# A change to a kernel

A Trainium2 kernel in raw Bass. Each change is traced through the code before it is run; then its result is given, and at the end why.

## The inputs

From the reference program:

~~~python
D_MODEL = 1024
BATCH = 1
SEQ = 512
DEPTH = 1
DEC_BATCH = 1
DEC_SEQ = 64
PAST_LEN = 512
CHUNK = 64
N_META = 16
RET_HEADS = 4
RET_DK = 64
RET_DV = 128
SWA_HEADS = 8
SWA_KV_HEADS = 2
SWA_HD = 64
WINDOW = 128
ROPE_THETA = 10000.0
N_GROUPS = 4
EXPERTS_PER_GROUP = 8
N_EXPERTS = N_GROUPS * EXPERTS_PER_GROUP
TOP_K_IN_GROUP = 2
EXPERT_FF = 256
EPS = 1e-6
NEG_INF = -1e30
RET_Q = RET_HEADS * RET_DK
RET_V = RET_HEADS * RET_DV
SWA_Q = SWA_HEADS * SWA_HD
SWA_KV = SWA_KV_HEADS * SWA_HD
MIX_WIDTH = RET_V + SWA_Q
IN_WIDTH = 2 * RET_Q + 2 * RET_V + SWA_Q + 2 * SWA_KV
SPLIT_POINTS = (RET_Q, 2 * RET_Q, 2 * RET_Q + RET_V, 2 * RET_Q + 2 * RET_V,
                2 * RET_Q + 2 * RET_V + SWA_Q, 2 * RET_Q + 2 * RET_V + SWA_Q + SWA_KV)
kernel_name = "hymba_retention_swa_hmoe_stream_step"
_drawn_inputs = setup_inputs
def setup_inputs(seed: int = 0) -> dict:
    key = jax.random.key(seed)
    ks = jax.random.split(key, 20)
    def nrm(k, shape, scale):
        return jax.random.normal(k, shape, jnp.float32) * scale
    return {
        "x_prompt": nrm(ks[0], (BATCH, SEQ, D_MODEL), 1.0),
        "x_sample": nrm(ks[1], (DEC_BATCH, DEC_SEQ, D_MODEL), 1.0),
        "cache_ret_state": nrm(ks[2], (DEPTH, DEC_BATCH, RET_HEADS, RET_DK, RET_DV), 0.1),
        "cache_swa_k": nrm(ks[3], (DEPTH, DEC_BATCH, WINDOW, SWA_KV_HEADS, SWA_HD), 1.0),
        "cache_swa_v": nrm(ks[4], (DEPTH, DEC_BATCH, WINDOW, SWA_KV_HEADS, SWA_HD), 1.0),
        "meta_tokens": nrm(ks[5], (N_META, D_MODEL), 1.0),
        "norm1_g": 1.0 + nrm(ks[6], (DEPTH, D_MODEL), 0.01),
        "w_in": nrm(ks[7], (DEPTH, D_MODEL, IN_WIDTH), D_MODEL ** -0.5),
        "q_norm_g": 1.0 + nrm(ks[8], (DEPTH, SWA_HD), 0.01),
        "k_norm_g": 1.0 + nrm(ks[9], (DEPTH, SWA_HD), 0.01),
        "ret_norm_g": 1.0 + nrm(ks[10], (DEPTH, RET_V), 0.01),
        "attn_sinks": nrm(ks[11], (DEPTH, SWA_HEADS), 0.5),
        "w_out": nrm(ks[12], (DEPTH, MIX_WIDTH, D_MODEL), MIX_WIDTH ** -0.5),
        "norm2_g": 1.0 + nrm(ks[13], (DEPTH, D_MODEL), 0.01),
        "w_group": nrm(ks[14], (DEPTH, D_MODEL, N_GROUPS), D_MODEL ** -0.5),
        "w_expert": nrm(ks[15], (DEPTH, D_MODEL, N_EXPERTS), D_MODEL ** -0.5),
        "w_gate": nrm(ks[16], (DEPTH, N_EXPERTS, D_MODEL, EXPERT_FF), D_MODEL ** -0.5),
        "w_up": nrm(ks[17], (DEPTH, N_EXPERTS, D_MODEL, EXPERT_FF), D_MODEL ** -0.5),
        "w_down": nrm(ks[18], (DEPTH, N_EXPERTS, EXPERT_FF, D_MODEL), EXPERT_FF ** -0.5),
    }
def setup_inputs(seed=0):
    import zlib
    import numpy as np
    out = dict(_drawn_inputs(seed))
    spreads = {}
    factors = {'norm1_g': 3.028,
     'q_norm_g': 8.0,
     'k_norm_g': 5.223,
     'ret_norm_g': 2.754,
     'attn_sinks': 8.0,
     'norm2_g': 3.124}
    for name, (base, spread) in spreads.items():
        noise = np.random.default_rng([zlib.crc32(name.encode()), seed]).standard_normal(out[name].shape)
        drawn = base * np.exp(spread * noise) if base else spread * noise
        out[name] = __import__('jax').numpy.asarray(drawn.astype(out[name].dtype))
    for name, factor in factors.items():
        out[name] = (out[name] * factor).astype(out[name].dtype)
    return out
~~~

## The kernel

This version passes the check below. Parts that the changes do not touch are left out, as marked.

~~~python
from contextlib import ExitStack
import numpy as np
import concourse.bass as bass
from concourse import mybir
ALU = mybir.AluOpType
ACT = mybir.ActivationFunctionType
F32 = mybir.dt.float32
F32R = mybir.dt.float32r
I32 = mybir.dt.int32
AX_X = mybir.AxisListType.X
P = 128
D = 1024
KD = D // P
SEQ, DEC, NMETA = 512, 64, 16
T_TOK = SEQ + DEC
T_ALL = T_TOK + NMETA
NT = 5
# ... lines 18 to 21 left out
QH, HD = 8, 64
# ... lines 23 to 27 left out
NE = NG * EPG
NPAIR = NE // 2
# ... lines 30 to 35 stand in the diff
EPS = 1e-6
NEG = -1e30
# ... lines 38 to 41 left out
SKV, SQ, RQK, RV, RG = range(5)
RING = 12
# ... lines 44 to 52 left out
ENTRIES = [(SKV, q) for q in range(4)] + [(c, k) for c in range(1, OUT0 + 2) for k in range(KD)]
ENTRY = {e: i for i, e in enumerate(ENTRIES)}
# ... lines 55 to 65 left out
def plan():
    lots = halves()
    at = {x: n for n, x in enumerate(lots)}
    before = [[] for _ in range(len(lots) + 8)]
    after = [[] for _ in range(len(lots) + 8)]
# ... lines 71 to 156 left out
def out_rows(t):
    return P if t < TAIL else DEC
def constants():
    p = np.arange(P)
    at, cols = {}, []
    def put(name, a):
        a = np.asarray(a, np.float32).reshape(P, -1)
        lo = sum(c.shape[1] for c in cols)
        at[name] = (lo, lo + a.shape[1])
        cols.append(a)
    put("ident", np.eye(P))
    put("causal", p[None, :] >= p[:, None])
    put("before", p[:, None] < p[None, :])
    put("ones", np.ones((P, P)))
    put("iota", np.tile(p + 1, (P, 1)))
    pos = np.zeros((NT, P), np.float32)
    for t in range(TAIL):
        pos[t] = NMETA + P * t + p
    pos[TAIL, :DEC] = NMETA + PAST + np.arange(DEC)
    pos[TAIL, DEC:DEC + NMETA] = np.arange(NMETA)
    half = HD // 2
    inv = np.float32(10000.0) ** (-np.arange(half, dtype=np.float32) / np.float32(half))
    ang = pos[:, :, None] * inv
    cos, sin = np.cos(ang), np.sin(ang)
    put("cos", np.concatenate([cos, cos], -1).transpose(1, 0, 2))
    put("sin", np.concatenate([-sin, sin], -1).transpose(1, 0, 2))
    gamma = 1.0 - 2.0 ** (-5.0 - np.arange(RH))
    step = np.stack([p, np.where(p < DEC, p, p - DEC)], 0)[..., None] + 1.0
    q_scale = gamma ** step
    k_scale = gamma ** -step * RDK ** -0.5
    put("ret_scale", np.concatenate([q_scale, k_scale], -1).transpose(1, 0, 2))
    head = 2 * np.arange(2)[None, :] + (p[:, None] >= 64)
    put("decay", np.stack([gamma[head] ** n for n in (P, DEC, NMETA)], 1))
    tok = np.arange(NT)[None, :] * P + p[:, None]
# ... lines 191 to 196 stand in the diff
    step(eng.tensor_scalar(y.bitcast(I32), x.bitcast(I32), -0.5, float(0x5F1FFFF9), ALU.mult, ALU.add))
    step(eng.tensor_tensor(a, y, y, ALU.mult))
    step(eng.tensor_tensor(a, a, x, ALU.mult))
    step(eng.tensor_scalar(a, a, -0.703952253, 0.703952253 * 2.38924456, ALU.mult, ALU.add))
# ... lines 201 to 203 left out
    step(eng.tensor_scalar(a, u, 0.375, -1.25, ALU.mult, ALU.add))
    step(eng.tensor_tensor(a, a, u, ALU.mult))
    step(eng.tensor_scalar(a, a, 1.875, None, ALU.add))
    step(eng.tensor_tensor(y if out is None else out, a, y, ALU.mult))
    return y
def stream_step(nc, consts, x_prompt, x_sample, cache_ret_state, cache_swa_k, cache_swa_v,
                meta_tokens, norm1_g, w_in, q_norm_g, k_norm_g, ret_norm_g, attn_sinks, w_out,
                norm2_g, w_group, w_gate, w_up, w_down,
# ... lines 212 to 218 stand in the diff
    w_out_v = w_out.rearrange("o (k p) n -> p (o k) n", p=P)
    gate_v = w_gate.rearrange("o e (p k) f -> (o e) p (k f)", p=P)
    up_v = w_up.rearrange("o e (p k) f -> (o e) p (k f)", p=P)
    down_v = w_down.rearrange("o e (p j) n -> (o e) p (j n)", p=P)
    with ExitStack() as ctx:
        def sb(name, shape, dt=F32):
            return ctx.enter_context(nc.sbuf_tensor(name, shape, dt))
        def sem(name):
            return ctx.enter_context(nc.semaphore(name))
        cst = sb("cst", [P, NCONST])
        def const(name, rows=P):
            return cst[0:rows, at[name][0]:at[name][1]]
        ident, iota, ones = const("ident"), const("iota"), const("ones")
# ... lines 232 to 235 left out
        with nc.sbuf_tensor("x_sb", [P, NT, D], F32) as x_sb:
            pass
# ... lines 238 to 241 left out
        sb("x_rest", [P, NT * D - DEEP * (4 * P + 2 * KEYS + 4 * P) - 2 * NT * HD])
        g1T = sb("g1T", [P, KD])
        g2_both = sb("g2_both", [P, 2, KD])
# ... lines 245 to 249 left out
        small = sb("small", [P, 160])
# ... lines 251 to 268 left out
        def sba(name, shape, dt=F32):
# ... lines 270 to 298 left out
        mix_hi = sba("mix_hi", [P, 4, T_TOK], F32R)
        mix_lo = sba("mix_lo", [P, 4, T_TOK], F32R)
        w_hi = sba("w_hi", [P, RING, 512], F32R)
        with nc.sbuf_tensor("w_raw", [P, RING, 512], F32) as w_raw:
            pass
        w_lo = sba("w_lo", [P, RING, 512], F32R)
        attn.close()
        xgT = sb("xgT", [P, 2, KD, P])
        xg_flat = xgT[:, :, :, :].rearrange("p u k n -> p (u k n)")
# ... lines 308 to 310 left out
        r4 = sb("r4", [P, NT, NG])
        r4b = sb("r4b", [P, NT, NG])
# ... lines 313 to 318 stand in the diff
        xg = rows
        with nc.sbuf_tensor("row_oh", [P, 2 * NT, P], F32R) as row_oh:
            pass
        y_sb = sb("y_sb", [P, 2, D])
# ... lines 323 to 331 stand in the diff
        tmp_k = glu_flat[:, 0:2 * NT * NE].rearrange("p (k t e) -> p k t e", k=2, t=NT)
        r32 = glu_flat[:, 2 * NT * NE:3 * NT * NE].rearrange("p (t g e) -> p t g e", t=NT, g=NG)
        rank1 = actv[:, 0:NT * NE].rearrange("p (t e) -> p t e", t=NT)
        oh_e = actT[:, :, :].rearrange("p a n -> p (a n)")[:, 0:2 * NT * EPG].rearrange(
# ... lines 336 to 342 left out
        rank_k, row_k, row_l = small[:, 60:70], small[:, 70:80], small[:, 80:90]
        lvl_a, lvl_b, level0 = small[:, 130:140], small[:, 140:150], small[:, 150:151]
        pair_dst = sb("pair_dst", [P, 2 * NT, 2 * NPAIR], F32R)
        wr_k = sb("wr_k", [P, 2, NT, 2])
        idx = sb("idx", [P, 2 * NPAIR], I32)
# ... lines 348 to 350 left out
        most = sb("most", [P, 1])
        most_i = sb("most_i", [P, 1], I32)
# ... lines 353 to 359 stand in the diff
        side3 = side[:, 2, :]
        found = acc[:, NT - 1, :]
        c_in = sem("c_in")
# ... lines 363 to 366 left out
        raw_in = [sem(f"raw_in{s}") for s in range(RING)]
# ... lines 368 to 439 left out
        gu_in = [sem(f"gu_in{s}") for s in range(4)]
        dn_in = [sem(f"dn_in{s}") for s in range(4)]
# ... lines 442 to 446 left out
        xg_ev = sem("xg_ev")
        gu_ps = sem("gu_ps")
# ... lines 449 to 451 left out
        aT_ev = sem("aT_ev")
        y_ps = sem("y_ps")
        y_ev = sem("y_ev")
        y_out = [sem(f"y_out{u}") for u in range(2)]
# ... lines 456 to 467 left out
        L_ye = sem("L_ye")
# ... lines 469 to 472 left out
        L_ips = sem("L_ips")
        L_wrn = sem("L_wrn")
# ... lines 475 to 480 stand in the diff
        STEPS = plan()
        def evicted(j):
# ... lines 483 to 487 left out
        for kind in {x[0] for x in STEPS}:
            for i, x in enumerate(y for y in STEPS if y[0] == kind):
# ... lines 490 to 496 left out
        def _(sp):
            xp = x_prompt.rearrange("o (t p) d -> p (o t) d", p=P)
            def load_x(t):
                if t < TAIL:
                    sp.dma_start(x_sb[:, t, :], xp[:, t, :]).then_inc(x_in[t], 16)
                else:
                    sp.dma_start(x_sb[0:DEC, TAIL, :], x_sample.rearrange("o s d -> (o s) d")).then_inc(x_in[t], 16)
            def load_weights(c, k):
                e = ENTRY[c, k]
                s = e % RING
                if e >= RING:
                    if k < 4:
                        sp.wait_ge(acc_done, NT * (c - 1))
                    else:
                        sp.wait_ge(half_used, c - 1)
# ... lines 512 to 521 left out
                sp.dma_start(dst, src).then_inc(raw_in[s], 16)
            def load_gu_of(p, e):
                for m, v in enumerate((gate_v, up_v)):
                    sp.dma_start(units(gu_unit(p, e) + m, 1)[:, 0, :], v[2 * p + e]).then_inc(gu_in[p % 4], 16)
# ... lines 526 to 528 left out
            def load_dn(p):
                for e in range(2):
                    sp.dma_start(units(dn_unit(p, e), 1)[:, 0, :], down_v[2 * p + e]).then_inc(dn_in[p % 4], 16)
            n_id = at["ident"][1]
            sp.dma_start(cst[:, 0:n_id], consts[:, 0:n_id]).then_inc(id_in, 16)
            load_x(ORDER[0])
            sp.dma_start(x_sb[DEC:DEC + NMETA, TAIL, :], meta_tokens).then_inc(x_in[TAIL], 16)
            sp.dma_start(g1T[:, :], norm1_g.rearrange("o (p k) -> p (o k)", k=KD)).then_inc(id_in, 16)
            for k in range(2):
                load_weights(SKV, k)
            load_x(ORDER[1])
            for k in range(2, 4):
# ... lines 541 to 547 stand in the diff
                for k in range(KD):
# ... lines 549 to 554 stand in the diff
            for t in ORDER:
                load_x(t)
            for k in range(4, KD):
# ... lines 558 to 560 left out
            sp.wait_ge(rm_lo, len(RUNITS))
            sp.wait_ge(rm_hi, len(RUNITS))
            sp.wait_ge(kv_out, 16 * 6)
            sp.wait_ge(st_out, 16 * 4)
            load_gu(0)
            for k in range(4, KD):
                load_weights(OUT1, k)
            load_gu(1)
            load_dn(0)
            sp.wait_ge(acc_done, NJ)
            load_gu(2)
# ... lines 572 to 578 stand in the diff
                    elif e:
                        sp.wait_ge(gu_ps, 1)
                    load_gu_of(p, e)
# ... lines 582 to 593 stand in the diff
                        sp.wait_ge(L_y, it + 1)
                        for e in range(2):
                            for m, v in enumerate((gate_v, up_v, down_v)):
                                sp.dma_start(units(2 * e + m if m < 2 else 4 + e, 1)[:, 0, :],
                                             v[bass.ds(p * 2 + e, 1)].rearrange("o p n -> p (o n)")
# ... lines 599 to 605 stand in the diff
                    row0 = k * T_TOK + P * t
                    sp.dma_start(y_tok(t, k)[0:n, :], y_d[row0:row0 + n, :]).then_inc(yg_in[t], 16)
            yp = y_prompt.rearrange("o (t p) d -> p (o t) d", p=P)
            ys = y_sample.rearrange("o s d -> (o s) d")
            for t in range(NT):
                sp.wait_ge(y_fin, t + 1)
                if t < TAIL:
                    sp.dma_start(yp[:, t, :], x_sb[:, t, :]).then_inc(fin_out, 16)
                else:
                    sp.dma_start(ys, x_sb[0:DEC, t, :]).then_inc(fin_out, 16)
            sp.wait_ge(fin_out, 16 * NT)
        @block.gpsimd
        def _(pool):
            rt = w_router[:, :, :]
            def alone():
                pool.sem_inc(pool_pass, 1)
            pool.dma_start(g2_both[:, :, :], norm2_g).then_inc(g_in, 16)
            pool.dma_start(retgT[:, :], ret_norm_g).then_inc(g_in, 16)
            pool.dma_start(qk_g[:, 0, :], q_norm_g.to_broadcast([P, HD])).then_inc(g_in, 16)
            pool.dma_start(qk_g[:, 1, :], k_norm_g.to_broadcast([P, HD])).then_inc(g_in, 16)
            pool.dma_start(sinks[:, :], attn_sinks.to_broadcast([P, QH])).then_inc(g_in, 16)
            pool.dma_start(w_router[:, :, :], w_group).then_inc(g_in, 16)
            steps = [0]
            def step(ins):
                ins.then_inc(root_step, 1)
                steps[0] += 1
                pool.wait_ge(root_step, steps[0])
            def low(e, b):
                s = e % RING
# ... lines 635 to 637 left out
            def factors(c, t, b):
                cols = qk_cols(c, t) if t is not None else slice(NT * QH, NT * (QH + 2))
# ... lines 640 to 643 left out
                pool.sem_inc(qk_root, 1)
            def ret_root(m, b):
# ... lines 646 to 651 left out
                pool.sem_inc(root_ready, 1)
# ... lines 653 to 661 left out
            def gather(p):
# ... lines 663 to 665 left out
                pool.indirect_dma_start(out=xg[:, u, :], out_offset=None, in_=hn_d,
                                        in_offset=bass.IndirectOffsetOnAxis(ap=idx[:, p:p + 1], axis=0),
                                        bounds_check=T_TOK - 1, oob_is_err=False).then_inc(xg_in[u], 16)
            def scatter(p):
                u = p % 2
                pool.wait_ge(y_ev, p + 1)
                pool.indirect_dma_start(out=y_d, out_offset=bass.IndirectOffsetOnAxis(
                                            ap=idx[:, NPAIR + p:NPAIR + p + 1], axis=0),
                                        in_=y_sb[:, u, :], in_offset=None,
                                        bounds_check=2 * T_TOK - 1, oob_is_err=False).then_inc(y_out[u], 16)
            pool.wait_ge(rows_clear, 1)
            pool.wait_ge(hn_out, 16 * NT)
# ... lines 678 to 684 stand in the diff
            pool.wait_ge(slots_ready, 1)
            n_most = pool.value_load(most_i[0:1, 0:1], min_val=0, max_val=T_TOK)
            with pool.If(n_most > CAP):
                pool.wait_ge(xg_ps, NPAIR)
                with pool.Fori(1, LEVELS) as lv:
                    pool.wait_ge(L_idx, lv)
                    alone()
                    with pool.Fori(0, NPAIR) as p:
# ... lines 693 to 695 left out
                        nc.gpsimd.tensor_copy(idx_now[:, 0, :], idx[:, bass.ds(p, 1)]).then_inc(L_col, 1)
                        nc.gpsimd.tensor_copy(idx_now[:, 1, :], idx[:, bass.ds(p + NPAIR, 1)]).then_inc(L_col, 1)
                        pool.wait_ge(L_col, it * 2 + 2)
                        alone()
                        pool.indirect_dma_start(out=xg[:, 0, :], out_offset=None, in_=hn_d,
                                                in_offset=bass.IndirectOffsetOnAxis(ap=idx_now[:, 0, 0:1], axis=0),
                                                bounds_check=T_TOK - 1, oob_is_err=False).then_inc(L_xg, 16)
                        pool.wait_ge(L_ye, it + 2)
                        alone()
                        pool.indirect_dma_start(out=y_d, out_offset=bass.IndirectOffsetOnAxis(
                                                    ap=idx_now[:, 1, 0:1], axis=0),
                                                in_=y_sb[:, 0, :], in_offset=None,
# ... lines 708 to 713 stand in the diff
            busy = {b: [] for b in range(SIDES)}
            def take(b):
                for s, n in busy[b]:
                    pe.wait_ge(s, n)
            def xT(t, half, b):
# ... lines 719 to 724 left out
                xv = x_sb[0:R, t, :].rearrange("p (q k) -> p k q", k=KD)
# ... lines 726 to 730 left out
            def job(c, t, half, b):
# ... lines 732 to 734 left out
                R = out_rows(t) if out else rows_of(t)
# ... lines 736 to 748 left out
                for kk in range(4 * half, 4 * half + 4):
# ... lines 750 to 752 left out
                    cols = slice(256 * (kk % 2), 256 * (kk % 2) + 256) if c == SKV else slice(0, 512)
# ... lines 754 to 952 left out
            def gate_up(u, at_e, xu):
                for k in range(KD):
                    for e in range(2):
                        l = mm(acc[64 * e:64 * e + 64, u, :].rearrange("p (m f) -> p m f", m=2),
                               xgT[:, xu, k, 64 * e:64 * e + 64], units(at_e[e], 2)[:, :, k * FF:k * FF + FF],
                               start=(k == 0), stop=(k == KD - 1))
# ... lines 959 to 964 left out
            def down(at_e):
                for n in range(2):
                    for j in range(2):
                        for e in range(2):
                            l = mm(acc[64 * e:64 * e + 64, 2 + n, :], actT[:, j, 64 * e:64 * e + 64],
                                   units(at_e[e], 1)[:, 0, j * D + n * 512:j * D + n * 512 + 512],
                                   start=(j == 0), stop=(j == 1))
                return l
            def rows_of_pair(p):
                u = p % 2
                if p:
                    pe.wait_ge(xg_ev, p)
                pe.wait_ge(xg_in[u], p // 2 * 16 + 16)
                rows_T(u).then_inc(xg_ps, 1)
            def gate_up_of(p):
                pe.wait_ge(xg_ev, p + 1)
                pe.wait_ge(gu_in[p % 4], p // 4 * 64 + 64)
                gate_up(p % 2, [gu_unit(p, e) for e in range(2)], p % 2).then_inc(gu_ps, 1)
# ... lines 983 to 988 stand in the diff
                if p:
                    pe.wait_ge(y_ev, p)
                down([dn_unit(p, e) for e in range(2)]).then_inc(y_ps, 1)
            pe.wait_ge(idx_ready, 1)
            rows_of_pair(0)
            pe.wait_ge(xg_in[1], 16)
            rows_T(1, acc[:, 2:4, :]).then_inc(xg_ps, 1)
            gate_up_of(0)
            gate_up_of(1)
            pe.wait_ge(wr_ready, 1)
            find_rows(32, pair_wr, row_oh.bitcast(F32)).then_inc(wr_ps, 1)
# ... lines 1000 to 1017 stand in the diff
                    pe.wait_ge(L_oh, lv)
                    find_rows(0, pair_dst, row_oh)
                    find_rows(32, pair_wr, row_oh.bitcast(F32)).then_inc(L_ips, 1)
                    with pe.Fori(0, NPAIR) as p:
# ... lines 1022 to 1026 left out
                        gate_up(0, (0, 2), 0).then_inc(L_gu, 1)
                        pe.wait_ge(L_act, it + 1)
                        act_T().then_inc(L_at, 1)
# ... lines 1030 to 1035 stand in the diff
            steps = [0]
            def step(ins):
                ins.then_inc(act_step, 1)
                steps[0] += 1
                act.wait_ge(act_step, steps[0])
# ... lines 1041 to 1048 left out
            def xT(t, half, b):
                R = rows_of(t)
                n = nth["xT", t, half]
                if half == 0:
# ... lines 1053 to 1057 left out
                    af(rqk[0:R, 0:2, :].rearrange("p a n -> p (a n)"), x_sb[0:R, t, :], ACT.Square,
                       accum_out=ssq[0:R, t:t + 1]).then_inc(sq_done, 1)
                act.wait_ge(xt_part, n)
                nc.scalar.copy(xT_hi[half][:, :, P * t:P * t + R], part[:, half, :, 0:R]).then_inc(xt_hi, 1)
# ... lines 1062 to 1096 left out
            def high(e, b):
                s = e % RING
                act.wait_ge(raw_in[s], 16 * (e // RING + 1))
                nc.scalar.copy(w_hi[:, s, :], w_raw[:, s, :]).then_inc(hi_done, 1)
# ... lines 1101 to 1115 left out
            def kT(t, b):
# ... lines 1117 to 1120 left out
                nc.scalar.copy(skT[:, P * t:P * t + R], sideA[:, b, 0:R]).then_inc(kT_ev, 1)
# ... lines 1122 to 1152 left out
            def value(i, b):
# ... lines 1154 to 1156 left out
                nc.scalar.copy(mix_hi[:, 2 * g + hh, P * t:P * t + R], sideA[:, b, 0:R]).then_inc(o_hi, 1)
# ... lines 1158 to 1163 left out
            def ret_T(m, b):
# ... lines 1165 to 1167 left out
                nc.scalar.copy(xT_hi_a[:, par:4:2, P * t:P * t + R], part_r[:, m % DEEP, :, 0:R]).then_inc(rm_hi, 1)
# ... lines 1169 to 1174 left out
            def square(n, t, b):
                R = out_rows(t)
# ... lines 1177 to 1180 left out
                if n:
                    act.dma_start(hn_d[P * t:P * t + R, :], x_sb[0:R, t, :]).then_inc(hn_out, 16)
                af(xsq[0:R, :], x_sb[0:R, t, 512 * n:512 * n + 512], ACT.Square,
# ... lines 1184 to 1193 left out
            af(small[:, 20:25], small[:, 25:30], ACT.Exp).then_inc(r_expd, 1)
            af(small[:, 155:156], ident[:, 0:1], ACT.Sigmoid)
            def pair_out(p):
                u = p % 2
                act.wait_ge(y_ps, p + 1)
                if p >= 2:
                    act.wait_ge(y_out[u], p // 2 * 16)
                nc.scalar.copy(y_sb[:, u, :], acc[:, 2:4, :].rearrange("p b n -> p (b n)")).then_inc(y_ev, 1)
            def pair_exp(p):
                act.wait_ge(gu_ps, p + 1)
                if p:
                    act.wait_ge(e_act, p)
# ... lines 1206 to 1220 stand in the diff
                    with act.Fori(0, NPAIR) as p:
                        it = (lv - 1) * NPAIR + p
                        act.wait_ge(L_gu, it + 1)
                        act.wait_ge(L_wrn, it + 1)
                        af(glu[:, 0, :], acc[:, 0, 0:FF], ACT.Sigmoid, scale=wr_now[:, 0, :]).then_inc(L_ex, 1)
                        act.wait_ge(L_y, it + 2)
                        act.wait_ge(L_done, it + 1)
                        nc.scalar.copy(y_sb[:, 0, :], acc[:, 2:4, :].rearrange("p b n -> p (b n)")).then_inc(L_ye, 1)
        @block.vector
        def _(dve):
            tt = nc.vector.tensor_tensor
            ts = nc.vector.tensor_scalar
            stt = nc.vector.scalar_tensor_tensor
            red = nc.vector.tensor_reduce
            steps = [0]
            def step(ins):
                ins.then_inc(dve_step, 1)
                steps[0] += 1
                dve.wait_ge(dve_step, steps[0])
            step(nc.vector.memset(ssq[:, :], 1.0))
            dve.sem_inc(ssq_clear, 1)
            step(nc.vector.memset(ssq_qk[:, :], 1.0))
            step(nc.vector.memset(ssq2[:, :, :], 1.0))
            dve.sem_inc(ssq_clear, 1)
            def xT_low(n):
# ... lines 1246 to 1248 left out
                dst = (slice(None), slice(None), slice(P * t, P * t + R))
                tt(xT_lo[half][dst], part[:, half, :, 0:R], xT_hi[half][dst].bitcast(F32), ALU.subtract
# ... lines 1251 to 1265 left out
            def rows_factor(b):
# ... lines 1267 to 1269 left out
                dve.sem_inc(rstd_ready, 1)
                dve.wait_ge(c_in, 16)
# ... lines 1272 to 1296 left out
            def sums(c, t, b):
                R, nh = rows_of(t), 2 if c == SKV else QH
                dve.wait_ge(raw_sq, nth["sums", c, t])
                red(ssq_qk[0:R, qk_cols(c, t)], h_sq[0:R, 0:nh * HD].rearrange("p (n d) -> p n d", n=nh), AX_X,
                    ALU.add).then_inc(raw_sq_used, 1)
# ... lines 1302 to 1343 left out
            def score(i, b):
# ... lines 1345 to 1358 left out
                tt(v[:, 6:8], sinks[0:R, h:h + 2], v[:, 2:4], ALU.add).then_inc(s_max, 1)
# ... lines 1360 to 1367 left out
            def value(i, b):
# ... lines 1369 to 1372 left out
                tt(mix_lo[:, 2 * g + hh, tok], sideA[:, b, 0:R], mix_hi[:, 2 * g + hh, tok].bitcast(F32),
                   ALU.subtract).then_inc(o_lo, 1)
# ... lines 1375 to 1382 left out
            def ret_scores(m, b):
# ... lines 1384 to 1387 left out
                tt(ret_aT[0:R, m % DEEP, :, 0:R], sideA[0:R, b, 0:2 * P].rearrange("p (j n) -> p j n", j=2)[:, :, 0:R],
                   causal[0:R, 0:R].unsqueeze(1).to_broadcast([R, 2, R]), ALU.mult).then_inc(ra_ev, 1)
            def ret_out(m, b):
# ... lines 1391 to 1404 left out
                ts(ms_r[0:R, q, :], ssq[0:R, 0:2], 1.0 / RDV, EPS, ALU.mult, ALU.add).then_inc(ms_ready, 1)
# ... lines 1406 to 1426 left out
            def ret_T(m, b):
# ... lines 1428 to 1433 left out
                tt(part_r[:, q, :, 0:R], sideA[:, b, 0:2 * P].rearrange("p (j n) -> p j n", j=2)[:, :, 0:R],
                   retgT[:, par:4:2].unsqueeze(2).to_broadcast([P, 2, R]), ALU.mult).then_inc(rm_part, 1)
                dve.wait_ge(rm_hi, m + 1)
                dst = (slice(None), slice(par, 4, 2), slice(P * t, P * t + R))
                tt(xT_lo_a[dst], part_r[:, q, :, 0:R], xT_hi_a[dst].bitcast(F32), ALU.subtract).then_inc(rm_lo, 1)
            def evict(c, t, b):
# ... lines 1440 to 1443 left out
                cols = slice(512 * (c - OUT0), 512 * (c - OUT0) + 512)
                dve.wait_ge(acc_done, j + 1)
                dve.wait_ge(x_in[t], 32 if t < TAIL else 48)
                tt(x_sb[0:R, t, cols], x_sb[0:R, t, cols], acc2[0:R, j % 2, :], ALU.add).then_inc(x2_add, 1)
# ... lines 1448 to 1456 left out
            def logit(n, t, b):
# ... lines 1458 to 1464 left out
                else:
                    tt(logits[0:R, t, :], logits[0:R, t, :], ps, ALU.add).then_inc(lg_ev, 1)
# ... lines 1467 to 1476 left out
            dve.sem_inc(ms2_rdy, 1)
# ... lines 1478 to 1511 left out
            dve.sem_inc(m_ready, 1)
# ... lines 1513 to 1542 left out
            dve.sem_inc(idx_ready, 1)
            def rows_in(p, at=side):
                u = p % 2
                dve.wait_ge(xg_ps, p + 1)
                if p >= 2:
                    dve.wait_ge(gu_ps, p - 1)
                tt(xgT[:, u], at[:, 0:2, :].rearrange("p b (j n) -> p (b j) n", j=4),
                   g2T.unsqueeze(2).to_broadcast([P, KD, P]), ALU.mult).then_inc(xg_ev, 1)
# ... lines 1551 to 1553 left out
            dve.sem_inc(r_exp, 1)
# ... lines 1555 to 1569 left out
            dve.sem_inc(wr_ready, 1)
            dve.sem_inc(slots_ready, 1)
            def rows_of_level(one):
                one(ts(lvl_a[:, :], rank_k[:, :], level0[:, 0:1], None, ALU.subtract))
                one(ts(lvl_b[:, :], lvl_a[:, :], 0.0, None, ALU.is_ge))
                one(stt(out=lvl_b[:, :], in0=lvl_a[:, :], scalar=float(CAP), in1=lvl_b[:, :], op0=ALU.is_lt, op1=ALU.mult))
                one(tt(lvl_a[:, :], lvl_a[:, :], row_k[:, :], ALU.add))
                one(tt(row_l[:, :], lvl_a[:, :], lvl_b[:, :], ALU.mult))
                one(tt(row_oh[:, :, :], iota.unsqueeze(1).to_broadcast([P, 2 * NT, P]),
                       row_l[:, :].unsqueeze(2).to_broadcast([P, 2 * NT, P]), ALU.is_equal))
            def glu_steps(u, wait, scales):
                stt(out=glu[:, 1, :], in0=acc[:, u, 0:FF], scalar=scales[0], in1=glu[:, 0, :],
                    op0=ALU.mult, op1=ALU.mult).then_inc(glu_step, 1)
                dve.wait_ge(glu_step, wait + 1)
                return stt(out=actv[:, :], in0=acc[:, u, FF:2 * FF], scalar=scales[1], in1=glu[:, 1, :],
# ... lines 1585 to 1590 left out
            def actT_in(p):
                dve.wait_ge(aT_ps, p + 1)
                if p:
                    dve.wait_ge(y_ps, p)
                nc.vector.tensor_copy(actT[:, :, :], side3[:, 0:2 * P].rearrange("p (j n) -> p j n", j=2)
                                      ).then_inc(aT_ev, 1)
            rows_in(1, acc[:, 2:4, :])
            dve.wait_ge(wr_ps, 1)
            step(to_wr())
            dve.sem_inc(wr_ev, 1)
            for p in range(NPAIR):
                act_in(p)
# ... lines 1603 to 1612 stand in the diff
                    def one(ins):
                        ins.then_inc(L_step, 1)
                        seen[0] += 1
                        dve.wait_ge(L_step, (lv - 1) * PER_LEVEL + seen[0])
                    one(ts(level0[:, :], level0[:, :], float(CAP), None, ALU.add))
                    rows_of_level(one)
                    assert seen[0] == PER_LEVEL
                    dve.sem_inc(L_oh, 1)
# ... lines 1621 to 1624 left out
                    with dve.Fori(0, NPAIR) as p:
                        it = (lv - 1) * NPAIR + p
                        dve.wait_ge(L_xt, it + 2)
                        tt(xgT[:, 0], side[:, 0:2, :].rearrange("p b (j n) -> p (b j) n", j=4),
                           g2T.unsqueeze(2).to_broadcast([P, KD, P]), ALU.mult).then_inc(L_xe, 1)
                        nc.vector.tensor_copy(wr_now[:, :, :], wr[:, :, bass.ds(p, 1)]).then_inc(L_wrn, 1)
                        dve.wait_ge(L_wrn, it + 1)
                        dve.wait_ge(L_ex, it + 1)
                        glu_steps(0, NPAIR + it, [wr_now[:, c, :] for c in range(2)]).then_inc(L_act, 1)
# ... lines 1634 to 1645 stand in the diff
_OUTS = [(1, SEQ, D), (1, DEC, D), (1, 1, RH, RDK, RDV), (1, 1, WINDOW, 2, HD), (1, 1, WINDOW, 2, HD),
         (1, 1, RH, RDK, RDV), (1, 1, WINDOW, 2, HD), (1, 1, WINDOW, 2, HD)]
def kernel(**inputs):
# ... lines 1649 to 1655 left out
    args.append(nc.dram_tensor("in_consts_dram", table.shape, _mybir.dt.float32, kind="ExternalInput").ap())
    for name in _INS:
        a = _np.ascontiguousarray(inputs[name])
        if name == "norm2_g":
            a = _np.stack([a.reshape(P, KD), a.reshape(KD, P).T], 1)
        if name == "w_group":
            a = _np.concatenate([a[0], _np.asarray(inputs["w_expert"])[0]], 1).reshape(KD, P, NG + NE)
# ... lines 1663 to 1666 left out
        args.append(nc.dram_tensor(f"in_{name}_dram", a.shape, _mybir.dt.from_np(a.dtype), kind="ExternalInput").ap())
    for i, shape in enumerate(_OUTS):
        args.append(nc.dram_tensor(f"out_{i}_dram", shape, _mybir.dt.float32, kind="ExternalOutput").ap())
# ... lines 1670 to 1672 left out
~~~

## The check

Each version is built for the chip and then run in the instruction-level simulator with its race detector on. The run must end, and the outputs must be finite and agree with the reference within bounds. A version can fail by a data race, a semaphore race, a deadlock, NaN or inf, wrong values, a read of memory that it has not written, or a refusal by the build. The simulator fills memory that was never written with NaN and refuses most reads of bytes that still belong to an earlier tile.

## Change 1, to the kernel above

~~~diff
--- before.py
+++ after.py
@@ -30,6 +30,10 @@
 FF = 256
 UNITS_A, UNITS_B = 10, 8
 NUNIT = UNITS_A + UNITS_B
+FIN_UNIT, YTOK_UNIT = 6, 10
+LAST = NPAIR - 1
+YOUT = [16 * (NPAIR // 2), 16 * (NPAIR // 2 - 1)]
+FIN_BANKS = [0, 4, 6, 2, 0]
 CAP = 64
 LEVELS = T_TOK // CAP
 PER_LEVEL = 7
@@ -191,6 +195,7 @@
     dest = np.stack([np.stack([tok, tok + T_TOK * k], -1) for k in range(2)], 1) - FAR
     put("dest", dest)
     put("pair_row1", np.tile(np.arange(NE) % 2 * CAP + 1, (P, 1)))
+    put("zeros", np.zeros((P, D)))
     return np.ascontiguousarray(np.concatenate(cols, 1)), at
 def root_steps(eng, step, x, tmp, out=None):
     u, y, a = tmp[:, 0], tmp[:, 1], tmp[:, 2]
@@ -212,7 +217,7 @@
                 y_prompt, y_sample, ret_prompt, k_prompt, v_prompt, ret_sample, k_sample,
                 v_sample):
     _, at = constants()
-    NCONST = consts.shape[1]
+    NCONST = at["zeros"][0]
     hn_d = nc.dram_tensor("hn_d", [T_TOK, D], F32, kind="Internal").ap()
     y_d = nc.dram_tensor("y_d", [2 * T_TOK, D], F32, kind="Internal").ap()
     w_in_v = w_in.rearrange("o (p k) n -> p (o k) n", p=P)
@@ -313,6 +318,10 @@
         oh_g = sb("oh_g", [P, NT, NG])
         glu = sb("glu", [P, 2, FF])
         glu_flat = glu[:, :, :].rearrange("p a n -> p (a n)")
+        with nc.sbuf_tensor("units_ahead", [P, FIN_UNIT, KD * FF], F32):
+            with nc.sbuf_tensor("y_last", [P, 2, D], F32R) as y_last:
+                with nc.sbuf_tensor("oh_last", [P, NT, P], F32R) as oh_last:
+                    pass
         w_moe_a = sb("w_moe_a", [P, UNITS_A, KD * FF])
         w_moe_b = sb("w_moe_b", [P, UNITS_B, KD * FF])
         rows = sb("rows", [P, 2, D])
@@ -323,9 +332,9 @@
         actv = sb("actv", [P, FF])
         actT = sb("actT", [P, 2, P])
         def gu_unit(p, e):
-            return (0 if p == 0 else 6 * p - 2) + 2 * e
+            return (0 if p == 0 else 6 * p - 2 if p < LAST else 6 * p) + 2 * e
         def dn_unit(p, e):
-            return (6 * p + 8 if p < NPAIR - 1 else 6 * p + 4) + e
+            return (6 * p + 8 if p < LAST - 1 else 6 * p + 4) + e
         def units(i, n):
             i %= NUNIT
             return w_moe_a[:, i:i + n, :] if i < UNITS_A else w_moe_b[:, i - UNITS_A:i - UNITS_A + n, :]
@@ -353,7 +362,7 @@
         w_k = sb("w_k", [P, 2, NT])
         def y_tok(t, k):
             n = 2 * t + k
-            return units(n // 2, 1)[:, 0, n % 2 * D:n % 2 * D + D]
+            return units(YTOK_UNIT + n // 2, 1)[:, 0, n % 2 * D:n % 2 * D + D]
         banks = ctx.enter_context(nc.psum_tensor("banks", [P, 8, 512], F32))
         acc2, sideA = banks[:, 0:2, :], banks[:, 2:8, :]
         acc, side = banks[:, 0:NT, :], banks[:, NT:8, :]
@@ -475,6 +484,14 @@
         L_done = sem("L_done")
         yg_in = [sem(f"yg_in{t}") for t in range(NT)]
         y_fin = sem("y_fin")
+        y_zero = sem("y_zero")
+        yl_hi = sem("yl_hi")
+        yl_lo = sem("yl_lo")
+        oh_fin = sem("oh_fin")
+        fin_ps = sem("fin_ps")
+        y_two = sem("y_two")
+        gu_last, dn_last = raw_in[4:8], raw_in[8:10]
+        raw_all = 16 * (len(ENTRIES) // RING)
         fin_out = sem("fin_out")
         st_out = sem("st_out")
         kv_out = sem("kv_out")
@@ -541,7 +558,7 @@
                 load_weights(SKV, k)
             for t in ORDER[2:]:
                 load_x(t)
-            sp.dma_start(cst[:, n_id:], consts[:, n_id:]).then_inc(c_in, 16)
+            sp.dma_start(cst[:, n_id:], consts[:, n_id:NCONST]).then_inc(c_in, 16)
             for k in range(KD):
                 load_weights(SQ, k)
             for c in (RQK, RV, RG):
@@ -549,6 +566,8 @@
                     load_weights(c, k)
             for k in range(4):
                 load_weights(OUT0, k)
+            for i in range(2 * T_TOK // P):
+                sp.dma_start(y_d[P * i:P * i + P, :], consts[:, NCONST:NCONST + D]).then_inc(y_zero, 16)
             sp.wait_ge(o_lo, len(UNITS))
             sp.wait_ge(o_hi, len(UNITS))
             sp.wait_ge(posted, 3 * NT)
@@ -572,7 +591,7 @@
             for u in range(2):
                 sp.wait_ge(xg_in[u], 16)
             load_dn(1)
-            for p in range(3, NPAIR):
+            for p in range(3, LAST):
                 for e in range(2):
                     if p > 3:
                         sp.wait_ge(gu_ps, p - 2)
@@ -582,12 +601,26 @@
                 if p > 3:
                     sp.wait_ge(y_ps, p - 3)
                 load_dn(p - 1)
-            sp.wait_ge(gu_ps, NPAIR - 2)
-            load_dn(NPAIR - 1)
+            sp.wait_ge(gu_ps, LAST - 2)
+            load_dn(LAST - 1)
+            sp.wait_ge(y_ps, LAST - 3)
+            for q in range(4):
+                ks = slice(2 * q * FF, 2 * q * FF + 2 * FF)
+                for e in range(2):
+                    for m, v in enumerate((gate_v, up_v)):
+                        sp.dma_start(units(gu_unit(LAST, e) + m, 1)[:, 0, ks], v[2 * LAST + e][:, ks]
+                                     ).then_inc(gu_last[q], 16)
+            sp.wait_ge(gu_ps, LAST - 1)
+            for n in range(2):
+                for e in range(2):
+                    dn = units(dn_unit(LAST, e), 1)[:, 0, :].rearrange("p (j n) -> p j n", j=2)
+                    sp.dma_start(dn[:, :, n * 512:n * 512 + 512],
+                                 down_v[2 * LAST + e].rearrange("p (j n) -> p j n", j=2)[:, :, n * 512:n * 512 + 512]
+                                 ).then_inc(dn_last[n], 16)
             sp.wait_ge(slots_ready, 1)
             n_most = sp.value_load(most_i[0:1, 0:1], min_val=0, max_val=T_TOK)
             with sp.If(n_most > CAP):
-                sp.wait_ge(y_ps, NPAIR)
+                sp.wait_ge(y_ps, NPAIR + 1)
                 with sp.Fori(1, LEVELS) as lv:
                     with sp.Fori(0, NPAIR) as p:
                         it = (lv - 1) * NPAIR + p
@@ -599,7 +632,7 @@
                                              ).then_inc(L_w, 16)
                 sp.wait_ge(L_done, NPAIR * (LEVELS - 1) + 1)
             for u in range(2):
-                sp.wait_ge(y_out[u], 8 * NPAIR)
+                sp.wait_ge(y_out[u], YOUT[u])
             for t in range(NT):
                 n = out_rows(t)
                 for k in range(2):
@@ -678,7 +711,8 @@
             pool.wait_ge(idx_ready, 1)
             for p in range(4):
                 gather(p)
-            for p in range(NPAIR):
+            pool.wait_ge(y_zero, 16 * (2 * T_TOK // P))
+            for p in range(LAST):
                 if p + 4 < NPAIR:
                     gather(p + 4)
                 scatter(p)
@@ -708,6 +742,11 @@
                                                 bounds_check=2 * T_TOK - 1, oob_is_err=False).then_inc(L_out, 16)
                         pool.wait_ge(L_out, it * 16 + 16)
                         pool.sem_inc(L_done, 1)
+            for t in range(1, NT):
+                R = out_rows(t)
+                pool.wait_ge(yg_in[t], 32)
+                nc.gpsimd.tensor_tensor(y_tok(t, 0)[0:R, :], y_tok(t, 0)[0:R, :], y_tok(t, 1)[0:R, :], ALU.add
+                                        ).then_inc(y_two, 1)
         @block.tensor
         def _(pe):
             mm = nc.tensor.matmul
@@ -983,6 +1022,35 @@
             def act_T_of(p):
                 pe.wait_ge(e_act, p + 1)
                 act_T().then_inc(aT_ps, 1)
+            def gate_up_last():
+                u = LAST % 2
+                pe.wait_ge(xg_ev, LAST + 1)
+                for k in range(KD):
+                    if k % 2 == 0:
+                        pe.wait_ge(gu_last[k // 2], raw_all + 64)
+                    for e in range(2):
+                        l = mm(acc[64 * e:64 * e + 64, u, :].rearrange("p (m f) -> p m f", m=2),
+                               xgT[:, u, k, 64 * e:64 * e + 64], units(gu_unit(LAST, e), 2)[:, :, k * FF:k * FF + FF],
+                               start=(k == 0), stop=(k == KD - 1))
+                l.then_inc(gu_ps, 1)
+            def down_last():
+                pe.wait_ge(aT_ev, LAST + 1)
+                pe.wait_ge(y_ev, LAST)
+                for n in range(2):
+                    pe.wait_ge(dn_last[n], raw_all + 32)
+                    for j in range(2):
+                        for e in range(2):
+                            l = mm(acc[64 * e:64 * e + 64, 2 + n, :], actT[:, j, 64 * e:64 * e + 64],
+                                   units(dn_unit(LAST, e), 1)[:, 0, j * D + n * 512:j * D + n * 512 + 512],
+                                   start=(j == 0), stop=(j == 1))
+                    l.then_inc(y_ps, 1)
+            def last_rows(i, t, n):
+                R, b = out_rows(t), FIN_BANKS[i] + n
+                pe.wait_ge(yl_hi, n + 1)
+                pe.wait_ge(yl_lo, n + 1)
+                cols = slice(n * 512, n * 512 + 512)
+                mm(banks[0:R, b, :], oh_last[:, t, 0:R], y_last[:, 0, cols], start=True, stop=False)
+                return mm(banks[0:R, b, :], oh_last[:, t, 0:R], y_last[:, 1, cols], start=False, stop=True)
             def down_of(p):
                 pe.wait_ge(aT_ev, p + 1)
                 pe.wait_ge(dn_in[p % 4], p // 4 * 32 + 32)
@@ -1000,18 +1068,22 @@
             rows_of_pair(2)
             act_T_of(0)
             down_of(0)
-            for p in range(2, NPAIR):
-                if p + 1 < NPAIR:
-                    rows_of_pair(p + 1)
+            for p in range(2, LAST):
+                rows_of_pair(p + 1)
                 act_T_of(p - 1)
                 gate_up_of(p)
                 down_of(p - 1)
-            act_T_of(NPAIR - 1)
-            down_of(NPAIR - 1)
+            act_T_of(LAST - 1)
+            down_of(LAST - 1)
+            gate_up_last()
+            act_T_of(LAST)
+            down_last()
             pe.wait_ge(slots_ready, 1)
             n_most = pe.value_load(most_i[0:1, 0:1], min_val=0, max_val=T_TOK)
             with pe.If(n_most > CAP):
-                pe.wait_ge(y_ev, NPAIR)
+                pe.wait_ge(y_ev, LAST)
+                pe.wait_ge(yl_hi, 2)
+                pe.wait_ge(yl_lo, 2)
                 pe.sem_inc(L_xt, 1)
                 pe.sem_inc(L_y, 1)
                 with pe.Fori(1, LEVELS) as lv:
@@ -1030,6 +1102,20 @@
                         pe.wait_ge(L_ae, it + 1)
                         pe.wait_ge(L_ye, it + 1)
                         down((4, 5)).then_inc(L_y, 1)
+                pe.wait_ge(L_ye, NPAIR * (LEVELS - 1) + 1)
+            pe.wait_ge(oh_fin, 1)
+            pe.wait_ge(aT_ev, NPAIR)
+            for n in range(2):
+                for i in range(3):
+                    l = last_rows(i, i, n)
+                    if n:
+                        l.then_inc(fin_ps, 1)
+            for i in (3, 4):
+                if i == 4:
+                    pe.wait_ge(y_fin, 1)
+                for n in range(2):
+                    l = last_rows(i, i, n)
+                l.then_inc(fin_ps, 1)
         @block.scalar
         def _(act):
             af = nc.scalar.activation
@@ -1206,15 +1292,19 @@
                 af(glu[:, 0, :], acc[:, p % 2, 0:FF], ACT.Sigmoid, scale=wr[:, 0, p:p + 1]).then_inc(e_exp, 1)
             act.wait_ge(wr_ev, 1)
             pair_exp(0)
-            for p in range(1, NPAIR):
+            for p in range(1, LAST):
                 pair_exp(p)
                 pair_out(p - 1)
-            pair_out(NPAIR - 1)
+            pair_out(LAST - 1)
+            pair_exp(LAST)
+            for n in range(2):
+                act.wait_ge(y_ps, NPAIR + n)
+                nc.scalar.copy(y_last[:, 0, n * 512:n * 512 + 512], acc[:, 2 + n, :]).then_inc(yl_hi, 1)
             act.wait_ge(slots_ready, 1)
             n_most = act.value_load(most_i[0:1, 0:1], min_val=0, max_val=T_TOK)
             with act.If(n_most > CAP):
-                act.wait_ge(y_out[0], 8 * NPAIR)
-                act.wait_ge(y_out[1], 8 * NPAIR)
+                act.wait_ge(y_out[0], YOUT[0])
+                act.wait_ge(y_out[1], YOUT[1])
                 act.sem_inc(L_ye, 1)
                 act.sem_inc(L_done, 1)
                 with act.Fori(1, LEVELS) as lv:
@@ -1603,10 +1693,20 @@
                 if p + 2 < NPAIR:
                     rows_in(p + 2)
                 actT_in(p)
+                if p == LAST - 1:
+                    step(nc.vector.tensor_copy(small[:, 156:157], idx[:, LAST:NPAIR]))
+                    for t in range(NT):
+                        l = stt(out=oh_last[:, t, :], in0=iota, scalar=float(P * t - 1),
+                                in1=small[:, 156:157].to_broadcast([P, P]), op0=ALU.add, op1=ALU.is_equal)
+                    l.then_inc(oh_fin, 1)
+            for n in range(2):
+                dve.wait_ge(yl_hi, n + 1)
+                tt(y_last[:, 1, n * 512:n * 512 + 512], acc[:, 2 + n, :],
+                   y_last[:, 0, n * 512:n * 512 + 512].bitcast(F32), ALU.subtract).then_inc(yl_lo, 1)
             n_most = dve.value_load(most_i[0:1, 0:1], min_val=0, max_val=T_TOK)
             with dve.If(n_most > CAP):
                 for u in range(2):
-                    dve.wait_ge(y_out[u], 8 * NPAIR)
+                    dve.wait_ge(y_out[u], YOUT[u])
                 with dve.Fori(1, LEVELS) as lv:
                     dve.wait_ge(L_done, (lv - 1) * NPAIR + 1)
                     seen = [0]
@@ -1634,12 +1734,17 @@
                         dve.wait_ge(L_at, it + 1)
                         nc.vector.tensor_copy(actT[:, :, :], side3[:, 0:2 * P].rearrange("p (j n) -> p j n", j=2)
                                               ).then_inc(L_ae, 1)
-            for t in range(NT):
-                R = out_rows(t)
+            for i in range(NT):
+                t, R = i, out_rows(i)
                 dve.wait_ge(yg_in[t], 32)
-                for k in range(2):
+                if t:
+                    dve.wait_ge(y_two, t)
+                for k in range(1 if t else 2):
                     step(tt(x_sb[0:R, t, :], x_sb[0:R, t, :], y_tok(t, k)[0:R, :], ALU.add))
-                dve.sem_inc(y_fin, 1)
+                dve.wait_ge(fin_ps, i + 1)
+                b = FIN_BANKS[i]
+                tt(x_sb[0:R, t, :], x_sb[0:R, t, :], banks[0:R, b:b + 2, :].rearrange("p b n -> p (b n)"), ALU.add
+                   ).then_inc(y_fin, 1)
 _INS = ["x_prompt", "x_sample", "cache_ret_state", "cache_swa_k", "cache_swa_v", "meta_tokens", "norm1_g",
         "w_in", "q_norm_g", "k_norm_g", "ret_norm_g", "attn_sinks", "w_out", "norm2_g", "w_group",
         "w_gate", "w_up", "w_down"]
~~~

### Trace

1. Hunks in order.
   - Constants: `FIN_UNIT`, `YTOK_UNIT`, `LAST`, `YOUT`, `FIN_BANKS`.
   - `constants()`: a trailing `zeros` block, with `NCONST` cut in front of it.
   - SBUF: aliases `y_last` and `oh_last` under `w_moe_a`, and new numbers in `gu_unit`, `dn_unit` and `y_tok`.
   - Six new semaphores. `gu_last` and `dn_last` borrow `raw_in[4:10]`.
   - SP: nine zero fills of `y_d`, split loads of the last pair, new wait counts.
   - Pool: a `y_zero` wait, 15 scatters, adds over `y_tok`.
   - PE: `gate_up_last`, `down_last`, `last_rows`, and an extra `L_ye` wait.
   - ACT: `y_last` high half, `YOUT` waits.
   - DVE: `oh_last`, `y_last` low half, and a final add from PSUM.

2. Constants. There are 32 experts (four groups of eight), so `NPAIR` is 16 and `LAST` 15. `YOUT` is [128, 112]. Scatters 0..14 give slot 0 eight (0,2,..,14) and slot 1 seven, so 128 and 112 are exact totals. `zeros` is put last, so `consts[:, NCONST:NCONST+D]` is the zero block, and `consts[:, n_id:NCONST]` matches the width of `cst`.

3. Do `y_last` and `oh_last` really fall on units 6 and 7? `units_ahead` takes 6 × 8192 = 49152 bytes, `y_last` 8192 (unit 6), `oh_last` 2560 (start of unit 7). Both are released before `w_moe_a` is placed at the same base with 10 units, the aliasing idiom also used for `row_oh`. Peak size stays below `w_moe_a`.

4. Unit reuse at the end, modulo 18.
   - gu11 64..67 → 10..13; dn11 74,75 → 2,3; gu12 70..73 → 16,17,0,1; dn12 → 8,9; gu13 76..79 → 4..7; dn13 86,87 → 14,15; gu14 82..85 → 10..13.
   - dn14 is 88,89 → 16,17, over gu12; `sp.wait_ge(gu_ps, LAST - 2)` = 13 covers gate_up(12).
   - gu15 is 90..93 → 0..3, over gu12 and dn11; `y_ps` ≥ 12 covers down(11).
   - dn15 is 94,95 → 4,5, over gu13; `gu_ps` ≥ 14 covers it.
   - Units 6 and 7 were last read by gate_up(13). `oh_last` is written after `actT_in(14)`, which waits `aT_ps` ≥ 15, later than gate_up(13) on PE; the Trainium skill's TensorE page has matmuls complete in program order. `y_last` waits `y_ps` ≥ 16. No later load targets 6 or 7; the level loop uses units 0..5.

5. Borrowed semaphores. If `OUT0` is 5, as the five names before it suggest (its line is left out), there are 4 + 48 = 52 entries, so 52 // 12 = 4 with remainder 4. Slots 0..3 get five loads, slots 4..11 four. `raw_in[4:10]` therefore rest at 64 = `raw_all`. Each `gu_last[q]` gets 4 × 16, waited at `raw_all + 64`; each `dn_last[n]` gets 2 × 16, waited at +32. Can an early weight wait be met by these? The loads follow `gu_ps` ≥ 13, far behind every weight use, so the order is established.

6. Split load contents. `ks` = 512q..512q+511 holds k = 2q and 2q+1, and PE waits `gu_last[k // 2]` at each even k. For down, columns n*512 of both j are loaded, matching `j * D + n * 512`. Both match.

7. Deadlock around the swapped end. PE now runs act_T(14), down(14), gate_up_last, act_T(15), down_last. ACT runs pair_out(14), which needs `y_ps` 15 from down(14), then pair_exp(15), which needs `gu_ps` 16 from gate_up_last. gate_up_last needs `xg_ev` 16, posted by DVE in trip 13. down_last needs `y_ev` 15 from pair_out(14) and `aT_ev` 16. SP needs only `gu_ps` 14 and `y_ps` 12 for its last loads. There is no cycle. `y_ps` ends at 17, which SP's branch awaits.

8. Zero fill. Nine blocks of 128 rows cover 1152 rows. Pool waits 144, the full count, before its first scatter. SP reads `y_d` after `y_out` reaches `YOUT`, so it is ordered behind Pool's wait and hence behind the fills. Rows of pair 15 at level 0 remain zero; higher levels still scatter their own rows for it.

9. Is the one-hot right? `iota` is column+1; adding `P * t - 1` gives 128t + column, compared with the slot's token in `small[:, 156:157]`. `oh_last.T @ y_last` sums the slots of a token, even if both experts of the pair hold it. An unused slot must carry an index beyond the tokens, as `bounds_check=T_TOK - 1` with `oob_is_err=False` implies; the line that builds `idx` is left out. The tail uses R = 64, excluding columns 576..639. `idx` is copied before any level rewrites it. Other uses of column 156 would be in left-out lines; the visible neighbour is 155.

10. `y_last` halves. ACT reads bank 2 after `y_ps` 16 while PE writes bank 3. DVE waits `yl_hi` n+1, then reads the bank ACT has left. High plus low in F32R follows the scheme of `mix_hi`/`mix_lo`, and the subtract has one PSUM input, which is legal.

11. Final banks: t0 (0,1), t1 (4,5), t2 (6,7), t3 (2,3), t4 (0,1).
   - `aT_ev` 16 puts DVE past act_in(15), its bank 0/1 reads, rows_in(15) on 5/6 and the side3 copy on 7. ACT's bank 1 read precedes the last DVE product.
   - Bank 4 was `found`, read before `wr_ev`.
   - Banks 2,3 wait on `yl_lo` 2, met while n = 1 ran for i = 0..2.
   - t4 reuses 0,1 after `y_fin` 1, posted by the DVE add that read them.
   - `fin_ps` rises once per tile after its second half. t0's add needs `fin_ps` 1 and `yg_in[0]`, neither waiting for t4, so there is no cycle.
   - Each bank starts a fresh group with `start=True`, and no bank holds two open groups.

12. Overflow branch. PE posts `L_y` only after `y_ev` 15, `yl_hi` 2 and `yl_lo` 2, so banks 2,3 are free for the loop. Eight levels × 16 pairs = 128 copies plus ACT's initial increment make `L_ye` 129 = `NPAIR * (LEVELS - 1) + 1`, so the added PE wait is reachable and protects banks 2,3. DVE overwrites `row_oh` only after `YOUT`, so `y_sb` is no longer read by a scatter.

13. `y_tok` now uses units 10..14. Their last readers are gate_up(14) and down(13). Slot 0 at 128 means scatter(14), hence `y_ev` 15, hence down(14), which follows both on PE. In the tail, Pool adds the two halves for t = 1..4 in SBUF, legal for GpSimd, each after `yg_in[t]` 32; DVE waits `y_two` ≥ t, then adds one half. For t = 0 DVE adds both and Pool stays out. The following PSUM add comes after a `step` wait on the same `x_sb` rows, and its `y_fin` is attached to the writing instruction.

14. Remaining doubt is in left-out lines: other `y_ev`/`y_ps` waits sized for 16, the total number of semaphores, and users of column 156. The riskiest access is `oh_last`/`y_last` lying inside weight units 6 and 7; the renumbered `gu_unit`/`dn_unit` keep 90..95 on units 0..5, and `dve.wait_ge(aT_ps, p + 1)` orders the first write behind the last weight read. No fault follows from the printed lines, so the version is expected to pass.

Verdict before the run: it passes the check (chance of passing: 83 in 100).

### Result

The version passed the check. It also gave the right result on a Trainium2 chip.

## Why change 1 passed

A near version failed with a semaphore race:

~~~text
SemaphoreRace: PE (I-3628) waits for semaphore $194 gu_in1 >= 256, which can be met by SP (I-282) (incremented it to 208), SP (I-283) (incremented it to 224), SP (I-285) (incremented it to 240), SP (I-286) (incremented it to 256) and also by SP (I-311) (incremented it to 272), SP (I-312) (incremented it to 288), SP (I-313) (incremented it to 304), SP (I-314) (incremented it to 320): on hardware the wait may pass after either.
~~~

From that version to this one:

~~~diff
--- before.py
+++ after.py
@@ -336,8 +336,4 @@
         def dn_unit(p, e):
             return (6 * p + 8 if p < LAST - 1 else 6 * p + 4) + e
-        def slice_in(q):
-            return gu_in[(LAST + q) % 4], (LAST + q) // 4 * 64 + 64
-        def half_in(n):
-            return dn_in[(LAST + n) % 4], (LAST + n) // 4 * 32 + 32
         def units(i, n):
             i %= NUNIT
@@ -495,4 +491,6 @@
         fin_ps = sem("fin_ps")
         y_two = sem("y_two")
+        gu_last, dn_last = raw_in[4:8], raw_in[8:10]
+        raw_all = 16 * (len(ENTRIES) // RING)
         fin_out = sem("fin_out")
         st_out = sem("st_out")
@@ -612,5 +610,5 @@
                     for m, v in enumerate((gate_v, up_v)):
                         sp.dma_start(units(gu_unit(LAST, e) + m, 1)[:, 0, ks], v[2 * LAST + e][:, ks]
-                                     ).then_inc(slice_in(q)[0], 16)
+                                     ).then_inc(gu_last[q], 16)
             sp.wait_ge(gu_ps, LAST - 1)
             for n in range(2):
@@ -619,5 +617,5 @@
                     sp.dma_start(dn[:, :, n * 512:n * 512 + 512],
                                  down_v[2 * LAST + e].rearrange("p (j n) -> p j n", j=2)[:, :, n * 512:n * 512 + 512]
-                                 ).then_inc(half_in(n)[0], 16)
+                                 ).then_inc(dn_last[n], 16)
             sp.wait_ge(slots_ready, 1)
             n_most = sp.value_load(most_i[0:1, 0:1], min_val=0, max_val=T_TOK)
@@ -1030,5 +1028,5 @@
                 for k in range(KD):
                     if k % 2 == 0:
-                        pe.wait_ge(*slice_in(k // 2))
+                        pe.wait_ge(gu_last[k // 2], raw_all + 64)
                     for e in range(2):
                         l = mm(acc[64 * e:64 * e + 64, u, :].rearrange("p (m f) -> p m f", m=2),
@@ -1040,5 +1038,5 @@
                 pe.wait_ge(y_ev, LAST)
                 for n in range(2):
-                    pe.wait_ge(*half_in(n))
+                    pe.wait_ge(dn_last[n], raw_all + 32)
                     for j in range(2):
                         for e in range(2):
~~~

The easiest place to break was the completion count of the split loads for pair 15. They are issued after `sp.wait_ge(gu_ps, LAST - 2)` (13) and `sp.wait_ge(y_ps, LAST - 3)` (12). Neither shows that PE has passed the wait of `gate_up_of(13)`, which is `gu_in[1]` at 13 // 4 * 64 + 64 = 256, or that the loads which that wait counts have landed.

The near version counted slice q = 2 on `gu_in[(15 + 2) % 4]`, again `gu_in[1]`. Its four increments, 272 to 320, are the second group in the message; 208 to 256 belong to pair 13. A late pair-13 load could therefore be covered by an early slice. The message supplies the rule, and the Trainium skill's DMA page agrees: two transfers in flight on one semaphore can fill each other's count.

Here `gu_last, dn_last = raw_in[4:8], raw_in[8:10]` removes that. Those semaphores served the dense weights, whose use ended before `sp.wait_ge(acc_done, NJ)`. They rest at `raw_all`, so `raw_all + 64` is met only by the four loads of one slice. The near version's `half_in(1)` likely had the same fault with `down_of(12)` on `dn_in[0]` at 128 (not run).

The trace in hindsight. The forecast was right. Step 5 decided it: `raw_in[4:10]` rest at 64, each slice adds 64 and each half adds 32, and the loads come after every dense-weight use. Recounted, the unit numbers of step 4, the `y_ps` total of 17, the `L_ye` total of 129 and the `y_out` totals of 128 and 112 all hold.

Step 5 assumed `OUT0` is 5, step 9 an out-of-range index in unused slots, step 11 that `found` is read before `wr_ev`; those lines are left out. The pass settles the doubts of step 14 about other waits, the semaphore total and column 156 for this build and these inputs. The branch under `n_most > CAP` is settled only if the inputs take it.

To carry over. When one transfer is split into slices counted on semaphores that earlier loads also use, check for each slice whether, before the slice is issued, the consumer has provably passed its earlier wait on that semaphore or the loads which that wait counts have provably landed. If neither holds, use a semaphore whose earlier waits are all over and count from its resting value.
